# A change to a kernel

A Trainium2 kernel in raw Bass. Each change is traced through the code before it is run; then its result is given, and at the end why.

## The inputs

From the reference program:

~~~python
D_MODEL = 1024
BATCH = 1
SEQ = 512
DEPTH = 2
CHUNK = 64
Q_BLOCK = 128
CONV_K = 4
EPS = 1e-6
GLA_HEADS = 4
GLA_DK = 64
GLA_DV = 128
GLA_QK = GLA_HEADS * GLA_DK
GLA_WIDTH = GLA_HEADS * GLA_DV
GLA_GATE_RANK = 16
GLA_GATE_TEMP = 16.0
DIFF_HEADS = 4
DIFF_DH = 64
DIFF_DV = 2 * DIFF_DH
DIFF_QK = DIFF_HEADS * 2 * DIFF_DH
DIFF_WIDTH = DIFF_HEADS * DIFF_DV
MIX_WIDTH = GLA_WIDTH + DIFF_WIDTH
GLA_CONV_WIDTH = 2 * GLA_QK + GLA_WIDTH
SPLIT_SIZES = (GLA_QK, GLA_QK, GLA_WIDTH, GLA_GATE_RANK, GLA_WIDTH,
               DIFF_QK, DIFF_QK, DIFF_WIDTH, DIFF_WIDTH)
IN_WIDTH = 2 * GLA_QK + 2 * GLA_WIDTH + GLA_GATE_RANK + 2 * DIFF_QK + 2 * DIFF_WIDTH
DEPTH_2 = 1
CHUNK_2 = 128
A_WIDTH = D_MODEL
A_HEADS = 8
A_HEAD_DIM = A_WIDTH // A_HEADS
B_WIDTH = D_MODEL
B_GROUPS = 16
B_GROUP_DIM = B_WIDTH // B_GROUPS
CONV_WIDTH = 3
D_FF = ((8 * D_MODEL // 3 + 127) // 128) * 128
N_IN = 2 * A_WIDTH + 3 * B_WIDTH + 2 * D_MODEL
_drawn_inputs = setup_inputs
def setup_inputs(seed=0):
    out = dict(first_inputs(seed))
    for name, value in second_inputs(seed + 1).items():
        if name != "x":
            out[name + "_2"] = value
    return out
def setup_inputs(seed=0):
    import zlib
    import numpy as np
    out = dict(_drawn_inputs(seed))
    spreads = {}
    factors = {'norm_g': 7.128,
     'w_gk': 3.165,
     'b_gk': 8.0,
     'gla_norm_g': 8.0,
     'qn_g': 8.0,
     'kn_g': 8.0,
     'lam_q1': 5.909,
     'lam_k1': 4.574,
     'lam_q2': 4.798,
     'lam_k2': 6.183,
     'diff_norm_g': 8.0,
     'sgu_norm_2': 200.0,
     'sgu_b_2': 200.0,
     'ffn2_norm_2': 83.912,
     'ffn1_norm_2': 8.0,
     'ffn1_w_in_2': 2.867,
     'ffn1_w_out_2': 2.875,
     'mix_norm_2': 5.925}
    for name, (base, spread) in spreads.items():
        noise = np.random.default_rng([zlib.crc32(name.encode()), seed]).standard_normal(out[name].shape)
        drawn = base * np.exp(spread * noise) if base else spread * noise
        out[name] = __import__('jax').numpy.asarray(drawn.astype(out[name].dtype))
    for name, factor in factors.items():
        out[name] = (out[name] * factor).astype(out[name].dtype)
    return out
~~~

## The kernel

This version passes the check below. Parts that the changes do not touch are left out, as marked.

~~~python
import math
from contextlib import ExitStack
import numpy as np
import concourse.bass as bass
import concourse.mybir as mybir
F32 = mybir.dt.float32
F32R = mybir.dt.float32r
ALU = mybir.AluOpType
ACT = mybir.ActivationFunctionType
AX_X = mybir.AxisListType.X
P = 128
D = 1024
S = 512
KT = D // P
TB = S // P
EPS = 1e-6
LAYERS = 2
# ... lines 18 to 25 left out
D_FF = 2816
FT = D_FF // P
FH = FT // 2
CW = 16 * P
FW = FH * P
NEG = -1.0e30
L_CONV, L_Q, L_K, L_V, L_Z, L_OUT = 4, 2, 2, 2, 4, 4
L_UNITS = L_Q + L_K + L_V + L_CONV + L_Z + L_OUT
M_V, M_U, M_CX, M_GB, M_MERGE, M_OUT = 4, 4, 8, 4, 16, 4
# ... lines 35 to 52 left out
    after = {}
# ... lines 54 to 116 left out
def lam_init(l):
    return 0.8 - 0.6 * math.exp(-0.3 * l)
def build(nc, ins, out):
    ctx = ExitStack()
    with ctx:
        def sem(name):
            return ctx.enter_context(nc.semaphore(name))
# ... lines 124 to 127 left out
        def at(name, shape, dt, offset):
            n = 4 * int(np.prod(shape[1:]))
            assert offset + n <= top, (name, offset + n, top)
            return nc.alloc_sbuf_tensor_at(name, shape, dt, offset=offset, align_bytes=4)
        def sb(name, shape, dt=F32):
            n = (4 * int(np.prod(shape[1:])) + 31) // 32 * 32
            t = at(name, shape, dt, cursor[0])
            cursor[0] += n
            return t
        ps = ctx.enter_context(nc.psum_tensor("ps", [P, 8, 512], F32))
        x = sb("x", [P, KT, S])
        xh = sb("xh", [P, KT, S], F32R)
        xl = sb("xl", [P, KT, S], F32R)
        raw = [sb(f"raw{u}", [P, CW]) for u in range(2)]
        wh = [sb(f"wh{u}", [P, CW], F32R) for u in range(2)]
        wl = [sb(f"wl{u}", [P, CW], F32R) for u in range(2)]
        ones = sb("ones", [P, P])
        ident = sb("ident", [P, P])
        later = sb("later", [P, P])
        inchunk = sb("inchunk", [P, 2])
        inhalf = sb("inhalf", [P, 2])
        eps = sb("eps", [P, 3])
        sumsq = sb("sumsq", [P, S])
        sq = sb("sq", [P, 2, S])
        tmp = sb("tmp", [P, 2, S])
        diag = sq[:, 1].rearrange("p (b c) -> p b c", b=TB)
        norm_sd = sb("norm_sd", [P, TB])
        norm_r = sb("norm_r", [P, TB])
        mod = sb("mod", [P, LAYERS, 24])
        b_ada = sb("b_ada", [P, LAYERS, 24])
        norm_g = sb("norm_g", [P, LAYERS, KT])
        gains = sb("gains", [P, 4, KT])
        c_col = sb("c_col", [P, KT])
        c_act = sb("c_act", [P, KT])
        conv_w = sb("conv_w", [P, LAYERS, KT, CONV_K])
        conv2_w = sb("conv2_w", [P, KT, 3])
        sgu_g = sb("sgu_g", [P, KT])
        qk_g = sb("qk_g", [P, LAYERS, 2])
        qkg = sb("qkg", [P, LAYERS])
        lam_in = sb("lam_in", [P, LAYERS, 4, DK])
        lam_p = sb("lam_p", [P, LAYERS, 2, DK])
        lam_s = sb("lam_s", [P, LAYERS, 2])
# ... lines 170 to 175 stand in the diff
        wr_raw = sb("wr_raw", [P, LAYERS, KT, RANK])
        arena = cursor[0]
        def place(name, shape, dt=F32):
            n = (4 * int(np.prod(shape[1:])) + 31) // 32 * 32
            t = at(name, shape, dt, cursor[0])
# ... lines 181 to 214 left out
        states = at("states", [P, NCH, 2, 256], F32, arena)
        log_a = at("log_a", [P, TB, 256], F32, at_kf)
        decay = at("decay", [P, TB, 256], F32, at_kf + 4096)
        gv = at("gv", [P, TB, WIDTH], F32, at_p)
        soft = k_sq
        wr_h = at("wr_h", [P, KT, P], F32R, at_p)
        wr_l = at("wr_l", [P, KT, P], F32R, at_p + 4096)
        o_gla = at("o_gla", [P, TB, WIDTH], F32, at_conv + 4 * S * 4)
        o = (o_gla, o_diff)
        ada_late = [at(f"ada_late{n}", [P, 2 * D], F32, (at_zg, at_zg + 8 * D, at_v)[n]) for n in range(LATE_BUFS)]
        mix_h = [at(f"mix_h{g}", [P, HEADS, S], F32R, (arena, at_conv + KT * S * 4)[g]) for g in range(2)]
        mix_l = [at(f"mix_l{g}", [P, HEADS, S], F32R, (arena + HEADS * S * 4, at_conv + 12 * S * 4)[g]) for g in range(2)]
        cursor[0] = arena
        fh = place("fh", [P, FT, S], F32R)
        fl = place("fl", [P, FT, S], F32R)
        gate = place("gate", [P, 2, S])
        r_bc = place("r_bc", [P, S])
        cursor[0] = arena
# ... lines 233 to 245 stand in the diff
        bs = at("bs", [P, KT, P], F32, at_ml + 4096)
        v2_sq = at("v2_sq", [P, D], F32, at_ml + 8192)
        ss_v = at("ss_v", [P, 3, TB], F32, at_ml + 12288)
        gc = place("gc", [P, 2, S])
        tpad = place("tpad", [P, 2, S + 2])
        y = at("y", [P, KT, S], F32, arena)
# ... lines 252 to 255 left out
        tile_done = sem("tile_done")
        banks_free = [sem(f"banks_free{u}") for u in range(2)]
        small_in = sem("small_in")
# ... lines 259 to 286 left out
        diag_ready = sem("diag_ready")
        norm_bc = sem("norm_bc")
        tmp_ready = sem("tmp_ready")
        high_ready = sem("high_ready")
        low_ready = sem("low_ready")
# ... lines 292 to 297 stand in the diff
        q_ss = sem("q_ss")
        q_scaled = sem("q_scaled")
        k_var = sem("k_var")
        k_root = sem("k_root")
        q_root = sem("q_root")
# ... lines 303 to 339 left out
        m_vn = sem("m_vn")
        m_gc = sem("m_gc")
        m_prod = sem("m_prod")
        sgu_in = sem("sgu_in")
        sgu_mm = sem("sgu_mm")
        sgu_free = sem("sgu_free")
        m_sig = sem("m_sig")
        m_sig_used = sem("m_sig_used")
        y_ready = sem("y_ready")
        y_out = sem("y_out")
# ... lines 350 to 356 stand in the diff
        segments = []
        for l in range(LAYERS):
            segments += [(ins[f"layer{l}_stream"], L_UNITS, CW)]
        segments += [(ins["ffn1_in_stream"], FT, CW), (ins["ffn1_out_stream"], 2 * KT, FW),
                     (ins["mixer_stream"], M_UNITS, CW),
                     (ins["ffn2_in_stream"], FT, CW), (ins["ffn2_out_stream"], 2 * KT, FW)]
        CHUNKS = sum(count for _, count, _ in segments)
        small = [
            (gains, ins["gains"]),
            (conv_w, ins["conv_w"]), (conv2_w, ins["conv2_w"]), (sgu_g, ins["sgu_g"]), (qk_g, ins["qk_g"]),
            (wr_raw, ins["w_lr"]),
        ]
        N_SMALL = 16 * (len(small) + 3 + LAYERS)
        @block.sync
        def _(sp):
            sp.dma_start(c_col[:], ins["c_col"]).then_inc(c_in, 16)
            sp.dma_start(x[:], ins["x_t"]).then_inc(x_in, 16)
            for k in range(KT):
                sp.dma_start(ada_w[k][:], ins["w_ada"][0, k, :, 0:2 * D]).then_inc(ada_landed[k], 16)
                if k in (0, 5):
                    u = k // 5
                    sp.dma_start(raw[u][:], ins["layer0_stream"][u]).then_inc(raw_landed[u], 16)
# ... lines 379 to 398 left out
        def _(pool):
            nc.gpsimd.memset(ones[:], 1.0).then_inc(pool_step, 1)
            nc.gpsimd.memset(ident[:], 0.0).then_inc(pool_step, 1)
# ... lines 402 to 405 left out
            nc.gpsimd.affine_select(out=ident[:], in_=ident[:], compare_op=ALU.not_equal, fill=1.0, base=0,
# ... lines 407 to 409 left out
            def split(size, i, chunk, u):
                pool.wait_ge(w_high, i * 2 + (chunk + u + 1))
                nc.gpsimd.tensor_tensor(wl[u][:, 0:size], raw[u][:, 0:size], wh[u][:, 0:size].bitcast(F32),
# ... lines 413 to 421 left out
        def _(act):
            def small_loads():
                act.dma_start(b_ada[:], ins["b_ada"]).then_inc(mod_in, 16)
                act.dma_start(norm_g[:], ins["norm_g"]).then_inc(mod_in, 16)
                for dst, src in small:
# ... lines 427 to 433 stand in the diff
                    act.dma_start(wgk[RANK:RANK + 1, l], ins["b_gk"][l:l + 1]).then_inc(small_in, 16)
            chain = [0]
            def link(ins_):
                chain[0] += 1
                ins_.then_inc(act_step, 1)
                act.wait_ge(act_step, chain[0])
            def take_high(chunk, i=0):
                if isinstance(i, int) and chunk >= CHUNKS:
                    return
                u = chunk % 2
                act.wait_ge(raw_landed[u], i * 16 + (16 * (chunk // 2) + 16))
                nc.scalar.activation(wh[u][:], raw[u][:], ACT.Copy).then_inc(w_high, 1)
            act.wait_ge(c_in, 16)
            nc.scalar.activation(c_act[:], c_col[:], ACT.Silu).then_inc(c_ready, 1)
            act.wait_ge(pool_step, 5)
            nc.scalar.activation(c_wide[:, :, 0], c_col[:], ACT.Silu).then_inc(c_ready, 1)
# ... lines 450 to 473 left out
            def output_squares(n, unit, chunk, count, gain=None):
# ... lines 475 to 478 left out
                for j in range(count):
# ... lines 480 to 482 left out
                    act.wait_ge(tile_done, 2 * (unit + j + 1))
# ... lines 484 to 486 left out
            def norm(n, splits=True):
# ... lines 488 to 491 left out
                if n == 0:
# ... lines 493 to 495 left out
                    nc.scalar.activation(tmp[:, 0], ps[:, 4], ACT.Copy).then_inc(rows_copied, 1)
                    act.wait_ge(mod_ready, 1)
                    for k in range(KT):
                        act.wait_ge(xn_ready, k + 1)
                        nc.scalar.activation(xh[:, k], xn[:, k], ACT.Identity, bias=mod[:, 0, k:k + 1],
# ... lines 501 to 504 left out
                take_high(first + 1)
                if splits:
                    for k in range(KT):
                        high(f"norm{n}", k, xh[:, k])
            def high(name, k, dst):
                at_ = SPLIT0[name] + k
                act.wait_ge(tmp_ready, at_ + 1)
                nc.scalar.activation(dst, tmp[:, k % 2], ACT.Copy).then_inc(high_ready, 1)
            act.wait_ge(consts, N_CONST)
            squares(0)
            small_loads()
            for l in range(LAYERS):
                unit0 = UNIT0[f"layer{l}"]
                norm(l)
                def empty(stage, j, t):
# ... lines 520 to 529 stand in the diff
                        dst = q[:, 2 * j + t]
                    else:
# ... lines 532 to 537 stand in the diff
                    nc.scalar.activation(mix_h[g][:, :, tb * P:tb * P + P],
                                         ps[:, mix_bank(j)].rearrange("p (h c) -> p h c", h=4),
                                         ACT.Copy, scale=o_g[:, l, g:g + 1]).then_inc(mix_high, 1)
                def exps(s):
                    qb, h, n = step(s)
# ... lines 543 to 551 left out
                def copy_turned(s):
# ... lines 553 to 556 left out
                    nc.scalar.activation(attn_t[:, s % 2, 0:n], ps[:, 6, 0:n], ACT.Copy
                                         ).then_inc(at_copied, 1)
                def copy_o(s):
                    qb, h, _ = step(s)
                    act.wait_ge(pv_done, l * STEPS + s + 1)
                    nc.scalar.activation(o_diff[:, qb, h * P:h * P + P], ps[:, 7, 0:P],
                                         ACT.Copy, scale=rz[:, s % TB, 0:1]).then_inc(o_copied, 1)
                for stage, *at_ in ORDER:
# ... lines 565 to 567 left out
                    elif stage == "lr":
                        act.wait_ge(glr_done, l + 1)
                        nc.scalar.activation(glr[0:RANK], ps[0:RANK, 4], ACT.Copy).then_inc(glr_copied, 1)
# ... lines 571 to 576 left out
                    elif stage == "ada_rows":
                        if l == 0:
# ... lines 579 to 581 left out
                            nc.scalar.activation(sumsq[:], ps[:, 2], ACT.Copy).then_inc(late_rows, 1)
                    elif stage == "conv_act":
                        for m in at_[0]:
                            act.wait_ge(conv_done, l * KT + m + 1)
                            nc.scalar.activation(conv[:, m], conv[:, m], ACT.Silu).then_inc(conv_act, 1)
# ... lines 587 to 599 left out
                    elif stage == "turn_v":
                        tb = at_[0]
                        act.wait_ge(gv_turned, l * TB + tb + 1)
                        nc.scalar.activation(gv[:, tb], ps[:, 4 + tb % 2], ACT.Copy).then_inc(gv_ready, 1)
                    elif stage == "read_out":
                        tb = at_[0]
                        act.wait_ge(gla_o, l * TB + tb + 1)
                        nc.scalar.activation(o_gla[:, tb].rearrange("p (a b c) -> p a b c", a=2, b=2),
                                             ps[:, 6:8, 0:256].rearrange("p b (a c) -> p a b c", a=2),
                                             ACT.Copy).then_inc(gla_copied, 1)
# ... lines 610 to 620 left out
                    elif stage == "turn_keys":
                        for h in at_[0]:
                            act.wait_ge(k_turned, l * HEADS + h + 1)
                            nc.scalar.activation(kf[:, h], ps[:, 2 + h % 2], ACT.Copy).then_inc(kf_ready, 1)
# ... lines 625 to 634 left out
                    elif stage == "z_act":
# ... lines 636 to 642 left out
                        nc.scalar.activation(gates, gates, ACT.Silu).then_inc(z_act, 1)
# ... lines 644 to 649 left out
                out_unit = unit0 + L_UNITS - L_OUT
                output_squares(l + 1, out_unit, out_unit, L_OUT, gains[:, 0] if l == LAYERS - 1 else None)
            def ffn(name, n, late):
                norm(n, splits=not late)
                if late:
                    act.wait_ge(norm_bc, n + 1)
                    nc.scalar.activation(r_bc[:], ps[:, 7], ACT.Copy).then_inc(r_copied, 1)
# ... lines 657 to 659 left out
                with act.Fori(0, FT // 2) as i:
                    for u in range(2):
                        if late:
                            act.wait_ge(gate_scaled, i * 2 + (gate0 + u + 1))
                            nc.scalar.activation(gate[:, u], gate[:, u], ACT.Silu).then_inc(ff_gate, 1)
                        else:
                            act.wait_ge(tile_done, i * 4 + (2 * unit + 2 * u + 1))
                            act.wait_ge(tmp_ready, i * 2 + (split + u - 1))
                            nc.scalar.activation(gate[:, u], ps[:, 2 * u], ACT.Silu).then_inc(ff_gate, 1)
                        act.wait_ge(tile_done, i * 4 + (2 * unit + 2 * u + 2))
                        take_high(chunk + 2 + u, i)
                        act.wait_ge(tmp_ready, i * 2 + (split + u + 1))
# ... lines 672 to 675 left out
                for m in range(KT):
# ... lines 677 to 680 left out
                    act.wait_ge(tile_done, 2 * (unit + m + 1))
# ... lines 682 to 687 left out
            for j in range(M_V):
                for t in range(2):
                    act.wait_ge(tile_done, 2 * unit + 2 * j + t + 1)
# ... lines 691 to 695 left out
            act.dma_start(ws_t[:], ins["sgu_w_t"]).then_inc(sgu_in, 16)
            act.dma_start(bs[:].rearrange("p h q -> p (h q)"), ins["sgu_b"].to_broadcast([P, KT * P])
                          ).then_inc(sgu_in, 16)
            unit += M_V
            chunk += M_V
            with act.Fori(0, M_U // 2) as i:
                for u in range(2):
                    for t in range(2):
                        act.wait_ge(tile_done, i * 4 + (2 * unit + 2 * u + t + 1))
                        if t:
                            take_high(chunk + u + 2, i)
                        nc.scalar.activation(u2[:, bass.ds(i * 4 + (2 * u + t), 1)],
# ... lines 708 to 714 left out
            with act.Fori(0, M_CX // 2) as i:
                for u in range(2):
                    act.wait_ge(tile_done, i * 4 + (2 * unit + 2 * u + 1))
                    act.wait_ge(m_prod, i * 2 + (u + 1))
                    nc.scalar.activation(gc[:, u], ps[:, 2 * u], ACT.Copy).then_inc(m_gc, 1)
                    act.wait_ge(tile_done, i * 4 + (2 * unit + 2 * u + 2))
# ... lines 721 to 733 stand in the diff
                for t in range(2):
                    act.wait_ge(tile_done, 2 * unit + 4 * j + t + 1)
                    if t:
                        take_high(chunk + 2 * j + 2)
                    if j:
# ... lines 739 to 741 left out
                act.sem_inc(banks_free[0], 2)
                act.wait_ge(tile_done, 2 * unit + 4 * j + 4)
                take_high(chunk + 2 * j + 3)
                high("merge", j, mh[:, j])
# ... lines 746 to 748 left out
            ffn("ffn2", 4, True)
            norm(5, splits=False)
        @block.tensor
        def _(pe):
            def products(bank_ap, wt, xk, first, last):
                (w0, w1), (x0, x1) = wt, xk
                nc.tensor.matmul(bank_ap, w0, x0, start=first, stop=False)
                nc.tensor.matmul(bank_ap, w0, x1, start=False, stop=False)
                return nc.tensor.matmul(bank_ap, w1, x0, start=False, stop=last)
            def claim(i, unit, u):
                pe.wait_ge(banks_free[u], i * 2 + (unit + 2))
            def chunk_ready(i, chunk, u):
                pe.wait_ge(w_ready, i * 2 + (chunk + u + 1))
            def feature_unit(i, unit, chunk, u, moving):
# ... lines 763 to 774 stand in the diff
                for k in range(KT):
                    w = slice(k * 256, k * 256 + 256)
                    nc.tensor.matmul(dst, xh[:, k, cols], wh[u][:, w], start=(k == 0), stop=False)
                    nc.tensor.matmul(dst, xl[:, k, cols], wh[u][:, w], start=False, stop=False)
                    last = nc.tensor.matmul(dst, xh[:, k, cols], wl[u][:, w], start=False,
                                            stop=(k == KT - 1))
                return last
            def token_unit(i, unit, chunk, u):
                claim(i, unit, u)
                chunk_ready(i, chunk, u)
                for tb in range(TB):
                    last = token_block(u, tb, 2 * u)
                    if tb % 2:
                        last.then_inc(tile_done, 1)
            def first_feature_unit(unit, chunk, moving, low0, sums_of=None):
                claim(0, unit, 0)
                chunk_ready(0, chunk, 0)
                for k in range(KT):
                    if sums_of is not None and k == KT // 2:
                        norm_sums(sums_of)
                    pe.wait_ge(low_ready, low0 + k + 1)
                    for t in range(2):
                        cols = slice((t * KT + k) * P, (t * KT + k + 1) * P)
                        last = products(ps[:, t], (wh[0][:, cols], wl[0][:, cols]),
                                        (moving[0][:, k], moving[1][:, k]), k == 0, k == KT - 1)
                        if k == KT - 1:
                            last.then_inc(tile_done, 1)
            def first_token_unit(unit, chunk, low0):
                claim(0, unit, 0)
                chunk_ready(0, chunk, 0)
                for k in range(KT):
                    pe.wait_ge(low_ready, low0 + k + 1)
                    w = slice(k * 256, k * 256 + 256)
                    for tb in range(TB):
                        cols = slice(tb * P, tb * P + P)
# ... lines 810 to 815 left out
                        if k == KT - 1 and tb % 2:
                            last.then_inc(tile_done, 1)
            def units(count, unit, chunk, body):
                with pe.Fori(0, count // 2) as i:
                    for u in range(2):
                        body(i, unit, chunk, u)
            both_x = [(xh, xl), (xh, xl)]
# ... lines 823 to 858 left out
            for l in range(LAYERS):
# ... lines 860 to 874 left out
                def part(stage, j, p):
# ... lines 876 to 885 left out
                    if stage in ("conv", "q"):
                        for k in range(half * KT // 2, (half + 1) * KT // 2):
                            cols = slice((t * KT + k) * P, (t * KT + k + 1) * P)
# ... lines 889 to 892 left out
                    if half:
                        last.then_inc(tile_done, 1)
                out_unit = unit0 + L_UNITS - L_OUT
# ... lines 896 to 902 left out
                def first_out(u, t, ks):
                    for k in ks:
                        cols = slice((t * KT + k) * P, (t * KT + k + 1) * P)
# ... lines 906 to 908 left out
                    if ks[-1] == KT - 1:
                        last.then_inc(tile_done, 1)
# ... lines 911 to 966 left out
                for stage, *at_ in ORDER:
# ... lines 968 to 972 left out
                    elif stage == "ada_turn":
                        if l == 0:
# ... lines 975 to 977 left out
                            for i in range(TB):
                                last = nc.tensor.transpose(ps[:, 3, i * P:i * P + P], sumsq[:, i * P:i * P + P],
                                                           ident[:])
                            last.then_inc(late_cols, 1)
                    elif stage == "lr":
                        pe.wait_ge(lr_w, l + 1)
                        for k in range(KT):
# ... lines 985 to 992 stand in the diff
                                                    start=True, stop=True)
                        last.then_inc(gate_mm, 1)
                    elif stage == "decay":
                        pe.wait_ge(loga_ready, l + 1)
# ... lines 997 to 1006 left out
                    elif stage == "turn_k":
                        pe.wait_ge(conv_act, l * KT + 4)
                        pe.wait_ge(decay_exp, 2 * l + 2)
                        for tb in range(TB):
                            for p in range(2):
                                c0 = (tb % 2) * 256 + p * P
                                last = nc.tensor.transpose(ps[:, 6 + tb // 2, c0:c0 + P],
                                                           conv[:, 2 + p, tb * P:tb * P + P], ident[:])
# ... lines 1015 to 1041 left out
                    elif stage == "turn_keys":
# ... lines 1043 to 1046 left out
                        for h in at_[0]:
                            if h >= 2:
                                pe.wait_ge(kf_ready, l * HEADS + h - 1)
                            for tb in range(TB):
                                last = nc.tensor.transpose(ps[:, 2 + h % 2, tb * P:tb * P + P],
                                                           k_tok[:, tb, h * P:h * P + P], ident[:])
# ... lines 1053 to 1063 left out
                            pv(s - 3)
                        if s < STEPS:
                            score(s)
                    elif stage == "mix":
                        turn_output(at_[0])
# ... lines 1069 to 1080 stand in the diff
                first_out(1, 1, gla)
                pe.wait_ge(mix_low, (l + 1) * 8)
                for u in range(2):
                    for t in range(2):
                        first_out(u, t, range(HEADS, KT))
# ... lines 1086 to 1088 left out
            def ffn(name, n, late):
                unit, chunk = UNIT0[name], CHUNK0[name]
                if late:
                    first_feature_unit(unit, chunk, (xh, xl), SPLIT0[f"norm{n}"], n)
                    norm_spread(n)
                else:
                    norm(n)
                    first_feature_unit(unit, chunk, (xh, xl), SPLIT0[f"norm{n}"])
                feature_unit(0, unit, chunk, 1, both_x)
                with pe.Fori(1, FT // 2) as i:
                    for u in range(2):
                        feature_unit(i, unit, chunk, u, both_x)
                unit += FT
                chunk += FT
                def output_tile(i, m, low0=None):
                    claim(i, unit, m)
                    for half in range(2):
                        pe.wait_ge(w_ready, i * 4 + (chunk + 2 * m + half + 1))
                        for kk in range(FH):
                            k = half * FH + kk
                            if low0 is not None:
                                pe.wait_ge(low_ready, low0 + k + 1)
                            cols = slice(kk * P, kk * P + P)
                            last = products(ps[:, 2 * m], (wh[half][:, cols], wl[half][:, cols]),
                                            (fh[:, k], fl[:, k]), k == 0, k == FT - 1)
                        if half == 0:
                            last.then_inc(half_used, 1)
                    last.then_inc(tile_done, 2)
                output_tile(0, 0, low0=SPLIT0[name])
# ... lines 1118 to 1124 left out
            first_token_unit(unit, chunk, SPLIT0["norm3"])
            token_unit(0, unit, chunk, 1)
            with pe.Fori(1, M_V // 2) as i:
                for u in range(2):
                    token_unit(i, unit, chunk, u)
            unit += M_V
            chunk += M_V
# ... lines 1132 to 1151 stand in the diff
                feature_unit(i, unit, chunk, 1, [(ah, al), (bh, bl)])
            unit += M_MERGE
            chunk += M_MERGE
            merged = [(mh, ml), (mh, ml)]
            first_feature_unit(unit, chunk, (mh, ml), SPLIT0["merge"])
            feature_unit(0, unit, chunk, 1, merged)
            with pe.Fori(1, M_OUT // 2) as i:
                for u in range(2):
                    feature_unit(i, unit, chunk, u, merged)
            ffn("ffn2", 4, True)
            norm(5)
        @block.vector
        def _(dve):
            chain = [0]
            def link(ins_):
                chain[0] = chain[0] + 1
                ins_.then_inc(dve_step, 1)
                dve.wait_ge(dve_step, chain[0])
            def low(name, k, dst, hi):
                at_ = SPLIT0[name] + k
                dve.wait_ge(high_ready, at_ + 1)
                nc.vector.tensor_tensor(dst, tmp[:, k % 2], hi.bitcast(F32), ALU.subtract).then_inc(low_ready, 1)
            def tmp_free(name, k):
                at_ = SPLIT0[name] + k
                if at_ >= 2:
                    dve.wait_ge(low_ready, at_ - 1)
            def add_square(n, m):
# ... lines 1179 to 1186 left out
                if m == KT - 2:
                    dve.wait_ge(sq_used, at_ + 1)
                    dve.sem_inc(sumsq_ready, 1)
            def norm_head(n):
                dve.wait_ge(norm_root, n + 1)
                dve.sem_inc(sq_used, 1)
# ... lines 1193 to 1196 left out
            def norm(n, gain, shift=None):
# ... lines 1198 to 1200 left out
                for k in range(KT):
# ... lines 1202 to 1208 left out
                    if shift is None:
                        nc.vector.scalar_tensor_tensor(out=tmp[:, k % 2], in0=x[:, k],
                                                       scalar=gain[:, k:k + 1], in1=ps[:, 7],
                                                       op0=ALU.mult, op1=ALU.mult).then_inc(tmp_ready, 1)
                    else:
                        link(nc.vector.tensor_tensor(tmp[:, k % 2], x[:, k], ps[:, 7], ALU.mult))
                        nc.vector.tensor_scalar(tmp[:, k % 2], tmp[:, k % 2], gain[:, k:k + 1],
                                                shift[:, k:k + 1], ALU.mult, ALU.add).then_inc(tmp_ready, 1)
# ... lines 1217 to 1220 left out
            def raw_low(n, gain, m):
                dve.wait_ge(high_ready, SPLIT0[f"norm{n}"] + m + 1)
                nc.vector.scalar_tensor_tensor(out=xl[:, m], in0=x[:, m], scalar=gain[:, m:m + 1],
                                               in1=xh[:, m].bitcast(F32), op0=ALU.mult, op1=ALU.subtract
                                               ).then_inc(low_ready, 1)
            def residual(n, unit, scale_of, whole_unit, late=False, gain=None):
                for m in range(KT):
# ... lines 1228 to 1233 left out
                    dve.wait_ge(tile_done, 2 * (unit + j) + (2 if whole_unit else t + 1))
# ... lines 1235 to 1242 left out
                    dve.sem_inc(banks_free[u], 2 if whole_unit else 1)
# ... lines 1244 to 1246 left out
            for u in range(2):
                dve.sem_inc(banks_free[u], 2)
# ... lines 1249 to 1281 left out
            def first_low(k):
                dve.wait_ge(high_ready, k + 1)
                nc.vector.tensor_tensor(xl[:, k], tmp[:, k % 2], xh[:, k].bitcast(F32), ALU.subtract
                                        ).then_inc(low_ready, 1)
# ... lines 1286 to 1293 left out
            modulation(0, slice(0, 16), ada_columns(5))
            scale_gain(0)
            dve.sem_inc(mod_ready, 1)
            dve.wait_ge(xn_ready, KT)
            for k in range(KT):
                if k >= 2:
                    dve.wait_ge(low_ready, k - 1)
                nc.vector.tensor_scalar(tmp[:, k % 2], xn[:, k], mod[:, 0, 8 + k:9 + k], mod[:, 0, k:k + 1],
                                        ALU.mult, ALU.add).then_inc(tmp_ready, 1)
                if k:
                    dve.wait_ge(tmp_ready, k)
                    first_low(k - 1)
            dve.wait_ge(tmp_ready, KT)
            first_low(KT - 1)
            rank_zeros()
            dve.wait_ge(small_in, N_SMALL)
            nc.vector.tensor_tensor(qkg[:], qk_g[:, :, 0], qk_g[:, :, 1], ALU.mult).then_inc(dve_step, 1)
            nc.vector.tensor_tensor(lam_p[:], lam_in[:, :, 0:4:2], lam_in[:, :, 1:4:2], ALU.mult
                                    ).then_inc(dve_step, 1)
            chain[0] += 2
            dve.wait_ge(dve_step, chain[0])
            rank_weights(0)
# ... lines 1316 to 1323 stand in the diff
                conv_zeros()
                if l == 0:
                    dve.wait_ge(lam_exp, 1)
                    for ll in range(LAYERS):
                        link(nc.vector.scalar_tensor_tensor(out=neglam[:, ll:ll + 1], in0=lam_e[:, ll, 1:2],
                                                            scalar=-lam_init(ll), in1=lam_e[:, ll, 0:1],
                                                            op0=ALU.add, op1=ALU.subtract))
# ... lines 1331 to 1333 left out
                def head_sums(g, tb):
                    o_sq = conv[:, 2 + tb % 2]
                    link(nc.vector.tensor_tensor(o_sq, o[g][:, tb], o[g][:, tb], ALU.mult))
                    link(nc.vector.tensor_reduce(ss_o[:, g, tb],
                                                 o_sq.rearrange("p (h d) -> p h d", d=P), AX_X, ALU.add))
                def gated_r(g, tb):
                    heads = o[g][:, tb].rearrange("p (h d) -> p h d", d=P)
                    link(nc.vector.tensor_tensor(heads, heads,
                                                 r_o[:, g, tb].unsqueeze(2).to_broadcast([P, HEADS, P]), ALU.mult))
                def gated_z(g, tb):
                    dve.wait_ge(z_act, 2 * l + g + 1)
                    if g:
                        copied("z", L_Z - 1, tb // 2)
# ... lines 1347 to 1356 left out
                def combine(s):
# ... lines 1358 to 1362 left out
                    nc.vector.scalar_tensor_tensor(out=prob[:, s % 2, 0:n], in0=ps[:, 3 + 2 * (s % 2), 0:n],
                                                   scalar=share[:, s % 2], in1=prob[:, s % 2, 0:n],
                                                   op0=ALU.mult, op1=ALU.add).then_inc(attn_ready, 1)
                def mix_lows(j):
# ... lines 1367 to 1369 left out
                    nc.vector.scalar_tensor_tensor(out=mix_l[g][:, :, tb * P:tb * P + P],
                                                   in0=ps[:, mix_bank(j)].rearrange("p (h c) -> p h c", h=4),
                                                   scalar=o_g[:, l, g:g + 1], in1=hi.bitcast(F32),
                                                   op0=ALU.mult, op1=ALU.subtract).then_inc(mix_low, 1)
                for stage, *at_ in ORDER:
                    if stage == "ada_turn":
                        if l == 0:
                            dve.wait_ge(late_cols, at_[0] + 1)
                            if at_[0] == 0:
                                modulation(0, slice(16, 24), ada_columns(3)[:, 0:2])
                                modulation(1, slice(0, 8), ada_columns(3)[:, 2:4])
                            else:
# ... lines 1382 to 1387 stand in the diff
                        link(nc.vector.tensor_scalar(conv[:, m], u_in[:, m, 0:S], conv_w[:, l, m, 0:1], None,
                                                     ALU.mult))
                        for j in range(1, CONV_K):
                            ins_ = nc.vector.scalar_tensor_tensor(
                                out=conv[:, m], in0=u_in[:, m, j:j + S], scalar=conv_w[:, l, m, j:j + 1],
                                in1=conv[:, m], op0=ALU.mult, op1=ALU.add)
# ... lines 1394 to 1422 left out
                    elif stage == "gla_ss":
                        dve.wait_ge(gla_copied, l * TB + at_[0] + 1)
                        head_sums(0, at_[0])
                        if at_[0] == TB - 1:
                            dve.sem_inc(o_var, 1)
# ... lines 1428 to 1435 left out
                    elif stage == "k_sums":
# ... lines 1437 to 1442 left out
                        if j:
                            dve.sem_inc(k_var, 1)
# ... lines 1445 to 1463 left out
                    elif stage == "diff_ss":
# ... lines 1465 to 1467 left out
                        if qb == 0:
                            dve.sem_inc(o_var, 1)
# ... lines 1470 to 1486 left out
            def ffn(name, n, gain, late=False):
                if late:
                    for k in range(KT):
                        dve.wait_ge(low_ready, SPLIT0[f"norm{n}"] + k + 1)
                        dve.sem_inc(tmp_ready, 1)
# ... lines 1492 to 1496 left out
                with dve.Fori(0, FT // 2) as i:
                    for u in range(2):
                        if late:
                            dve.wait_ge(tile_done, i * 4 + (2 * unit + 2 * u + 1))
                            dve.wait_ge(tmp_ready, i * 2 + (split + u - 1))
# ... lines 1502 to 1504 left out
                        dve.wait_ge(tile_done, i * 4 + (2 * unit + 2 * u + 2))
                        dve.wait_ge(low_ready, i * 2 + (split + u - 1))
                        nc.vector.tensor_tensor(tmp[:, u], ps[:, 2 * u + 1], gate[:, u], ALU.mult
                                                ).then_inc(tmp_ready, 1)
                        dve.wait_ge(tmp_ready, i * 2 + (split + u + 1))
                        dve.sem_inc(banks_free[u], 2)
                        dve.wait_ge(high_ready, i * 2 + (split + u + 1))
                        nc.vector.tensor_tensor(fl[:, bass.ds(i * 2 + u, 1)], tmp[:, u:u + 1],
                                                fh[:, bass.ds(i * 2 + u, 1)].bitcast(F32), ALU.subtract
                                                ).then_inc(low_ready, 1)
# ... lines 1515 to 1521 left out
            dve.sem_inc(m_prod, 2)
            for u in range(2):
                dve.wait_ge(banks_free[u], emptied(unit + 3, 1))
            for tb in range(TB):
                link(nc.vector.tensor_tensor(v2_sq[:], v2[:, tb], v2[:, tb], ALU.mult))
                link(nc.vector.tensor_reduce(ss_v[:, 0, tb:tb + 1], v2_sq[:], AX_X, ALU.add))
            dve.sem_inc(m_root_in, 1)
# ... lines 1529 to 1532 left out
            dve.sem_inc(m_vn, 1)
            unit += M_V + M_U
            for j in range(M_CX):
                u = j % 2
                dve.wait_ge(m_gc, j + 1)
                dve.wait_ge(tile_done, 2 * (unit + j) + 2)
                link(nc.vector.tensor_tensor(tpad[:, u, 1:S + 1], ps[:, 2 * u + 1], gc[:, u], ALU.mult))
                dve.sem_inc(banks_free[u], 2)
                dve.sem_inc(m_prod, 1)
                link(nc.vector.tensor_scalar(cv[:, j], tpad[:, u, 0:S], conv2_w[:, j, 0:1], None, ALU.mult))
                for tap in (1, 2):
                    link(nc.vector.scalar_tensor_tensor(out=cv[:, j], in0=tpad[:, u, tap:tap + S],
                                                        scalar=conv2_w[:, j, tap:tap + 1], in1=cv[:, j],
# ... lines 1546 to 1572 stand in the diff
                dve.wait_ge(tile_done, 2 * unit + 4 * j + 4)
                tmp_free("merge", j)
                for t in range(2):
                    link(nc.vector.tensor_tensor(gc[:, t], ps[:, 2 + t], gc[:, t], ALU.mult))
                dve.sem_inc(banks_free[1], 2)
                nc.vector.tensor_tensor(tmp[:, j % 2], gc[:, 0], gc[:, 1], ALU.add).then_inc(tmp_ready, 1)
                dve.wait_ge(tmp_ready, SPLIT0["merge"] + j + 1)
                dve.sem_inc(m_sig_used, 2)
                low("merge", j, ml[:, j], mh[:, j])
            unit += M_MERGE
            residual(4, unit, lambda m: 1.0, False, gain=gains[:, 2])
            ffn("ffn2", 4, gains[:, 2], True)
# ... lines 1585 to 1604 left out
def kernel(x, c, w_ada, b_ada, norm_g, w_in, conv_w, w_gk, b_gk, gla_norm_g, qn_g, kn_g, lam_q1, lam_k1,
# ... lines 1606 to 1628 left out
    at, cols = 0, {}
    for name, n in (("gq", 256), ("gk", 256), ("gv", 512), ("lr", RANK), ("gz", 512), ("dq", 512),
                    ("dk", 512), ("dv", 512), ("dz", 512)):
        cols[name] = slice(at, at + n)
# ... lines 1633 to 1650 left out
    ins = {name: nc.dram_tensor(name, a.shape, F32, kind="ExternalInput").ap() for name, a in arrays.items()}
# ... lines 1652 to 1655 left out
~~~

## The check

Each version is built for the chip and then run in the instruction-level simulator with its race detector on. The run must end, and the outputs must be finite and agree with the reference within bounds. A version can fail by a data race, a semaphore race, a deadlock, NaN or inf, wrong values, a read of memory that it has not written, or a refusal by the build. The simulator fills memory that was never written with NaN and refuses most reads of bytes that still belong to an earlier tile.

## Change 1, to the kernel above

~~~diff
--- before.py
+++ after.py
@@ -170,6 +170,7 @@
         lam_e = sb("lam_e", [P, LAYERS, 2])
         neglam = sb("neglam", [P, LAYERS])
         o_g = sb("o_g", [P, LAYERS, 2])
+        o_rows = sb("o_rows", [2 * LAYERS, P])
         c_wide = sb("c_wide", [P, KT, 32])
         wgk = sb("wgk", [RANK + 1, LAYERS, GLA_QK])
         glr = sb("glr", [32, S])
@@ -233,13 +234,13 @@
         at_v2 = cursor[0]
         v2 = place("v2", [P, TB, D])
         u2 = place("u2", [P, KT, S])
-        bh = at("bh", [P, KT, S], F32R, at_v2)
+        mh = at("mh", [P, KT, S], F32R, at_v2)
         bl = at("bl", [P, KT, S], F32R, at_v2 + KT * S * 4)
         ah = place("ah", [P, KT, S], F32R)
         al = place("al", [P, KT, S], F32R)
         at_m = cursor[0]
         cv = place("cv", [P, KT, S])
-        mh = at("mh", [P, KT, S], F32R, at_m)
+        bh = at("bh", [P, KT, S], F32R, at_m)
         at_ml = cursor[0]
         ml = place("ml", [P, KT, S], F32R)
         ws_t = at("ws_t", [P, KT, P], F32, at_ml)
@@ -292,6 +293,8 @@
         lr_w = sem("lr_w")
         glr_done = sem("glr_done")
         glr_copied = sem("glr_copied")
+        og_turned = sem("og_turned")
+        og_ready = sem("og_ready")
         conv_done = sem("conv_done")
         conv_act = sem("conv_act")
         q_sq = sem("q_sq")
@@ -350,7 +353,7 @@
         SPLIT0 = {}
         n = 0
         for name, count in (("norm0", 8), ("norm1", 8), ("norm2", 8), ("ffn1", FT), ("norm3", 8),
-                            ("sgu", 8), ("gb", 8), ("merge", 8), ("norm4", 8), ("ffn2", FT)):
+                            ("sgb", 2 * 8), ("merge", 8), ("norm4", 8), ("ffn2", FT)):
             SPLIT0[name] = n
             n += count
         block = ctx.enter_context(nc.Block())
@@ -427,7 +430,7 @@
                     act.dma_start(dst[:], src).then_inc(small_in, 16)
                 act.dma_start(lam_in[:], ins["lam"].to_broadcast([P, LAYERS * 4 * DK])
                               .rearrange("p (l a d) -> p l a d", l=LAYERS, a=4)).then_inc(small_in, 16)
-                act.dma_start(o_g[:], ins["o_g"].rearrange("o (l a d) -> (o d) l a", l=LAYERS, a=2), allow_slow_non_contiguous=True
+                act.dma_start(o_rows[:], ins["o_g"].rearrange("o (r d) -> (o r) d", r=2 * LAYERS)
                               ).then_inc(small_in, 16)
                 act.dma_start(wgk[0:RANK], ins["w_gk"]).then_inc(small_in, 16)
                 for l in range(LAYERS):
@@ -520,10 +523,11 @@
                     unit = unit0 + PART0[stage] + j
                     u = unit % 2
                     act.wait_ge(tile_done, 2 * unit + t + 1)
-                    if t:
+                    last = (stage, j) == ("z", L_Z - 1)
+                    if t and not last:
                         take_high(unit + 2)
                     bank = ps[:, t]
-                    func = ACT.Silu if (stage, j) == ("z", L_Z - 1) else ACT.Copy
+                    func = ACT.Silu if last else ACT.Copy
                     if stage == "conv":
                         dst = u_in[:, 2 * j + t, CONV_K - 1:]
                     elif stage == "q":
@@ -532,6 +536,8 @@
                         dst = {"k": k_tok, "v": v, "z": zg}[stage][:, 2 * t:2 * t + 2, 256 * j:256 * j + 256]
                         bank = bank.rearrange("p (b c) -> p b c", b=2)
                     nc.scalar.activation(dst, bank, func).then_inc(banks_free[u], 1)
+                    if t and last:
+                        take_high(unit + 2)
                 def mix_highs(j):
                     g, tb = j // TB, j % TB
                     act.wait_ge(o_turned, l * 8 + j + 1)
@@ -721,13 +727,12 @@
                     take_high(chunk + u + 2, i)
             unit += M_CX
             chunk += M_CX
-            for h in range(KT):
-                high("sgu", h, ah[:, h])
-            for j in range(M_GB):
-                high("gb", 2 * j, bh[:, 2 * j])
-                act.wait_ge(tile_done, 2 * (unit + j + 1))
-                take_high(chunk + j + 2)
-                high("gb", 2 * j + 1, bh[:, 2 * j + 1])
+            for m in range(KT):
+                high("sgb", 2 * m, ah[:, m])
+                if m % 2:
+                    act.wait_ge(tile_done, 2 * (unit + m // 2 + 1))
+                    take_high(chunk + m // 2 + 2)
+                high("sgb", 2 * m + 1, bh[:, m])
             unit += M_GB
             chunk += M_GB
             for j in range(KT):
@@ -763,12 +768,13 @@
                 claim(i, unit, u)
                 chunk_ready(i, chunk, u)
                 for t in range(2):
-                    mh_, ml_ = moving[t]
-                    for k in range(KT):
-                        cols = slice((t * KT + k) * P, (t * KT + k + 1) * P)
-                        last = products(ps[:, 2 * u + t], (wh[u][:, cols], wl[u][:, cols]),
-                                        (mh_[:, k], ml_[:, k]), k == 0, k == KT - 1)
-                    last.then_inc(tile_done, 1)
+                    feature_tile(u, t, moving[t])
+            def feature_tile(u, t, moving):
+                for k in range(KT):
+                    cols = slice((t * KT + k) * P, (t * KT + k + 1) * P)
+                    last = products(ps[:, 2 * u + t], (wh[u][:, cols], wl[u][:, cols]),
+                                    (moving[0][:, k], moving[1][:, k]), k == 0, k == KT - 1)
+                last.then_inc(tile_done, 1)
             def token_block(u, tb, bank):
                 cols = slice(tb * P, tb * P + P)
                 dst = ps[:, bank + tb // 2, (tb % 2) * 256:(tb % 2) * 256 + 256]
@@ -985,8 +991,13 @@
                             last = products(ps[:, 4], (wr_h[:, k], wr_l[:, k]), (xh[:, k], xl[:, k]),
                                             k == 0, k == KT - 1)
                         last.then_inc(glr_done, 1)
+                        if l == 0:
+                            pe.wait_ge(small_in, N_SMALL)
+                            nc.tensor.transpose(ps[:, 5, 0:2 * LAYERS], o_rows[:], ident[0:2 * LAYERS, 0:2 * LAYERS]
+                                                ).then_inc(og_turned, 1)
                     elif stage == "gate":
                         pe.wait_ge(glr_copied, l + 1)
+                        pe.wait_ge(og_ready, 1)
                         for tb in range(TB):
                             last = nc.tensor.matmul(ps[:, 4 + tb // 2, (tb % 2) * 256:(tb % 2) * 256 + 256],
                                                     glr[0:RANK + 1, tb * P:tb * P + P], wgk[:, l],
@@ -1069,12 +1080,13 @@
                 pe.wait_ge(mix_low, l * 8 + TB)
                 for u in range(2):
                     claim(0, out_unit, u)
-                    chunk_ready(0, out_unit, u)
+                chunk_ready(0, out_unit, 0)
                 gla = range(HEADS)
                 first_out(0, 0, gla)
                 first_out(0, 1, gla)
                 turn_output(4)
                 turn_output(5)
+                chunk_ready(0, out_unit, 1)
                 first_out(1, 0, gla)
                 turn_output(6)
                 turn_output(7)
@@ -1132,20 +1144,26 @@
             units(M_U + M_CX, unit, chunk, lambda i, a, b, u: feature_unit(i, a, b, u, both_x))
             unit += M_U + M_CX
             chunk += M_U + M_CX
-            pe.wait_ge(m_vn, 1)
-            pe.wait_ge(sgu_in, 32)
-            for h in range(KT):
+            def gate_block(h):
                 if h >= 2:
                     pe.wait_ge(sgu_free, h - 1)
                 for c in range(TB):
                     last = nc.tensor.matmul(ps[:, 4 + h % 2, c * P:c * P + P], v2[:, c, h * P:h * P + P],
                                             ws_t[:, h], start=True, stop=True)
                 last.then_inc(sgu_mm, 1)
-            units(M_GB, unit, chunk, lambda i, a, b, u: feature_unit(i, a, b, u, both_x))
+            pe.wait_ge(m_vn, 1)
+            pe.wait_ge(sgu_in, 32)
+            for j in range(M_GB):
+                i, u = j // 2, j % 2
+                claim(i, unit, u)
+                chunk_ready(i, chunk, u)
+                for t in range(2):
+                    gate_block(2 * j + t)
+                    feature_tile(u, t, (xh, xl))
             unit += M_GB
             chunk += M_GB
             feature_unit(0, unit, chunk, 0, both_x)
-            pe.wait_ge(low_ready, SPLIT0["gb"] + KT)
+            pe.wait_ge(low_ready, SPLIT0["sgb"] + 2 * KT)
             feature_unit(0, unit, chunk, 1, [(ah, al), (bh, bl)])
             with pe.Fori(1, M_MERGE // 2) as i:
                 feature_unit(i, unit, chunk, 0, both_x)
@@ -1316,8 +1334,6 @@
             link(nc.vector.tensor_scalar(qkg[:], qkg[:], DK ** -0.5, None, ALU.mult))
             nc.vector.tensor_reduce(lam_s[:], lam_p[:], AX_X, ALU.add).then_inc(lam_ready, 1)
             for l in range(LAYERS):
-                link(nc.vector.tensor_scalar(o_g[:, l, 1:2], o_g[:, l, 1:2], 1.0 - lam_init(l), None, ALU.mult))
-            for l in range(LAYERS):
                 unit0 = UNIT0[f"layer{l}"]
                 if l:
                     norm(l, mod[:, l, 8:16], mod[:, l, 0:8])
@@ -1382,6 +1398,14 @@
                                 modulation(1, slice(8, 24), ada_columns(3))
                                 scale_gain(1)
                             dve.sem_inc(late_mod, 1)
+                    elif stage == "lr":
+                        if l == 0:
+                            dve.wait_ge(og_turned, 1)
+                            link(nc.vector.tensor_copy(o_g[:].rearrange("p l a -> p (l a)"), ps[:, 5, 0:2 * LAYERS]))
+                            for ll in range(LAYERS):
+                                link(nc.vector.tensor_scalar(o_g[:, ll, 1:2], o_g[:, ll, 1:2], 1.0 - lam_init(ll),
+                                                             None, ALU.mult))
+                            dve.sem_inc(og_ready, 1)
                     elif stage == "conv":
                         m = at_[0]
                         copied("conv", m // 2, m % 2)
@@ -1546,27 +1570,24 @@
                                                         op0=ALU.mult, op1=ALU.add))
             unit += M_CX
             dve.wait_ge(sgu_in, 32)
-            for h in range(KT):
-                dve.wait_ge(sgu_mm, h + 1)
-                tmp_free("sgu", h)
+            for m in range(KT):
+                dve.wait_ge(sgu_mm, m + 1)
+                tmp_free("sgb", 2 * m)
                 link(nc.vector.scalar_tensor_tensor(
-                    out=tmp[:, h % 2].rearrange("p (c q) -> p c q", c=TB),
-                    in0=ps[:, 4 + h % 2].rearrange("p (c q) -> p c q", c=TB), scalar=sgu_g[:, h:h + 1],
-                    in1=bs[:, h].unsqueeze(1).to_broadcast([P, TB, P]), op0=ALU.mult, op1=ALU.add))
+                    out=tmp[:, 0].rearrange("p (c q) -> p c q", c=TB),
+                    in0=ps[:, 4 + m % 2].rearrange("p (c q) -> p c q", c=TB), scalar=sgu_g[:, m:m + 1],
+                    in1=bs[:, m].unsqueeze(1).to_broadcast([P, TB, P]), op0=ALU.mult, op1=ALU.add))
                 dve.sem_inc(sgu_free, 1)
-                nc.vector.tensor_tensor(tmp[:, h % 2], tmp[:, h % 2], u2[:, h], ALU.mult).then_inc(tmp_ready, 1)
-                if h:
-                    low("sgu", h - 1, al[:, h - 1], ah[:, h - 1])
-            low("sgu", KT - 1, al[:, KT - 1], ah[:, KT - 1])
-            for m in range(KT):
+                nc.vector.tensor_tensor(tmp[:, 0], tmp[:, 0], u2[:, m], ALU.mult).then_inc(tmp_ready, 1)
                 u, t = m // 2 % 2, m % 2
                 dve.wait_ge(tile_done, 2 * (unit + m // 2) + t + 1)
-                tmp_free("gb", m)
-                nc.vector.tensor_tensor(tmp[:, m % 2], ps[:, 2 * u + t], cv[:, m], ALU.mult
+                tmp_free("sgb", 2 * m + 1)
+                nc.vector.tensor_tensor(tmp[:, 1], ps[:, 2 * u + t], cv[:, m], ALU.mult
                                         ).then_inc(tmp_ready, 1)
-                dve.wait_ge(tmp_ready, SPLIT0["gb"] + m + 1)
+                dve.wait_ge(tmp_ready, SPLIT0["sgb"] + 2 * m + 2)
                 dve.sem_inc(banks_free[u], 1)
-                low("gb", m, bl[:, m], bh[:, m])
+                low("sgb", 2 * m, al[:, m], ah[:, m])
+                low("sgb", 2 * m + 1, bl[:, m], bh[:, m])
             unit += M_GB
             for j in range(KT):
                 dve.wait_ge(m_sig, 2 * j + 2)
~~~

### Trace

1. Hunks in diff order.
- `o_rows` [4, 128], 512 bytes per partition.
- `mh` moves to `at_v2` (the bytes of `v2`); `bh` moves to `at_m` (the bytes of `cv`).
- Semaphores `og_turned` and `og_ready`.
- `SPLIT0`: "sgu" 8 and "gb" 8 become "sgb" 16.
- The `o_g` DMA now fills `o_rows` with contiguous rows.
- ACT `empty`: the last z unit's `take_high` comes after its activation.
- ACT gating loop: interleaved highs.
- PE: `feature_tile` factored out; a transpose into bank 5 in "lr"; `og_ready` wait in "gate"; a later `chunk_ready(0, out_unit, 1)`; gate blocks interleaved with feature tiles.
- DVE: `o_g` scaling moves into "lr"; the sgu and gb loops merge.

2. Does `o_rows` still fit? Through `tmp` the cursor is 110176: 98304 for x, xh, xl, raw, wh and wl, then 1536 + 96 + 2048 + 4096 + 4096. From `norm_sd` to `o_g` it reaches 114528. With `o_rows` 115040, `c_wide` 116064, `wgk` 118112, `glr` 120160, `wr_raw` 121184, which is `arena`. The mixer adds six 16384-byte buffers, 4096 for `gc` and 4128 for `tpad`: 227712. The Trainium skill gives 224 KiB active, 229376 bytes, so 1664 remain if `top` is that figure. The definition of `top` and the layer buffers are left out. The old kernel already reached 227200, so `top` is not the 208 KiB figure. A refusal over 512 bytes cannot be shown, and some risk remains.

3. Is `o_g` the same data? `o_g` was `(l a d)` read as d, l, a. Now row r = 2l + a holds d = 0..127. The transpose gives `ps[d, 5, r]`, and `tensor_copy` into `"p l a -> p (l a)"` restores d, l, a. Operand `o_rows` [4, 128] with `ident[0:4, 0:4]` gives [128, 4]; all start at partition 0, and the output is 4 fp32 words in one bank. `N_SMALL` is unchanged: 6 + 3 + 2 transfers, and `o_rows` replaces `o_g` one for one. PE waits the full count, so no partial DMA count can pass.

4. Who else uses bank 5 around "lr"? `modulation(0, slice(0, 16), ada_columns(5))` on DVE looks like a reader of bank 5. It stands before `rank_weights(0)`, and PE waits `lr_w` before the lr products and the transpose. The incrementing line of `lr_w` is left out; `rank_weights(0)` follows the modulation on DVE's queue and its weights are what `lr_w` announces. The next printed bank 5 writer is "gate", which waits `og_ready`, raised after the linked copy and the two linked scalings. ACT's copy of `glr` reads bank 4, not 5.

5. Can DVE's "lr" stage block the rest? It waits `og_turned`, from PE's own "lr" stage, which needs `lr_w`, the split inputs and `small_in`; DVE work for those precedes the loop, and ACT issues the small loads before its layer loop. The full `ORDER` is left out, but PE stages ahead of "lr" would need a DVE stage after it to make a cycle, and no printed line shows one. Layer 1 skips the copy, and `og_ready` stays at 1, so its gate passes.

6. Is `o_g` read before it is made? ACT reads it in `mix_highs` after `o_turned`, raised by PE after "gate", which waited `og_ready`. DVE reads it in `mix_lows`, after its own links. The removed DVE loop had no wait of its own beyond its links.

7. ACT `empty`, last z unit: with t = 1, `tile_done` is still awaited before the activation, and `take_high(unit + 2)` follows on the same queue. Thus `wh[u]` is overwritten only after both tiles of the unit are done. On PE, `first_out(0, ...)` uses slot 0, after `chunk_ready(0, out_unit, 0)`; the first use of slot 1, `first_out(1, 0, gla)`, has the moved wait directly before it. `turn_output(4)` and `(5)` read neither weight slot.

8. Counts in the merged loop. `SPLIT0["sgb"]` = 8+8+8+22+8 = 54; "merge" is 70, as before. Every slot base stays even.
- m = 0: DVE waits `sgu_mm` 1 and `low_ready` 53, writes `tmp[:, 0]`, links, raises `sgu_free` to 1, multiplies by `u2[:, 0]` (`tmp_ready` 55). It then waits for tile 0 and `low_ready` 54, writes `tmp[:, 1]` (56), waits 56, frees the bank, and runs low 54 and 55.
- ACT: high 54 waits 55; high 55 waits 56. For m = 0 no tile wait stands between them, so both lows can run.
- m = 3: DVE waits `low_ready` 59, so index 58, the prior user of `tmp[:, 0]`, is finished; then 60 covers index 59 in `tmp[:, 1]`. The lows themselves waited the highs, so ACT's reads are finished too.
- m = 7: `tmp_ready` 70, lows 68 and 69 end at `low_ready` 70, exactly the wait `SPLIT0["sgb"] + 2 * KT`.

9. Is there a cycle among PE, DVE and ACT? PE j = 0 runs blocks 0 and 1 with no `sgu_free` wait and tiles 0 and 1. At j = 1, block 2 waits `sgu_free` 1 (DVE m = 0, before its tile wait); block 3 waits 2, needing DVE to finish m = 0, whose tile 0 was issued long before. At j = 2 the claim on slot 0 needs DVE m = 0 and 1; `chunk_ready` needs `take_high(chunk + 2)`, done by ACT at m = 1 after high 56 and `tile_done` of unit 0. ACT then does high 57. At j = 3, block 7 waits 6, DVE m = 5, whose tile is in unit 2. Each dependency points backward. The first claim waits only on the CX stage, which needs no gate block.

10. PSUM: gate blocks use banks 4 and 5, tiles banks 0 to 3. Block h rewrites bank 4 + h % 2 only after `sgu_free` h - 1, which means DVE has read block h - 2. Tiles keep the claim protocol.

11. Does `bh[:, m]` over `cv[:, m]` destroy data? DVE reads `cv[:, m]` in the instruction that raises `tmp_ready` to 54 + 2m + 2; ACT writes `bh[:, m]` after that value. `bl[:, m]` overlays `u2[:, m]`: DVE waits the same `tmp_ready` value, past the `u2` read, before writing. Later columns are distinct bytes.

12. Does `mh` over `v2` meet a late read? `v2` is last read by gate block 7. ACT writes `mh[:, j]` after merge tiles are done on PE, whose matmuls complete in program order. `ah`, `al`, `bh` and `bl`, still read by later merge units, are disjoint from `mh`. `y` and `fh` start at `arena` like `mh`: `fh` comes after the ffn2 units, behind the output units that read `mh`, and `y` after that.

13. Weighing: no race, stale count or cycle was found. The riskiest new access is ACT writing `bh[:, m]` onto `cv[:, m]`, closed by the `tmp_ready` wait in `high("sgb", 2 * m + 1, bh[:, m])`. Left over are the unseen `top` and `ORDER`, with a build refusal or an unseen bank 5 user as remote alternatives. The forecast is that the version will pass.

Verdict before the run: it passes the check (chance of passing: 88 in 100).

### Result

The version passed the check.

## Why change 1 passed

A near version failed with a data race:

~~~text
RaceCondition: Single-core race (core 0)
WRITE(bh_143) without proper synchronization with prior op READ(v2_141) which is PE instruction #5790, but this WRITE is only synchronized with PE instructions through #5789.
Prior Instruction I-6746 :  PE Matmult out=[dt.float32@ps_set+2560:[[4096, 128], [1, 128]]] in=[dt.float32@ws_t_150_set+128:[[1024, 128], [1, 128]], dt.float32@v2_141_set+128:[[4096, 128], [1, 128]]] start_tensor_calc=True stop_tensor_calc=True tile_size=(128, 128) tile_position=(0, 0) 
[cut]
~~~

From that version to this one:

~~~diff
--- before.py
+++ after.py
@@ -235,5 +235,5 @@
         v2 = place("v2", [P, TB, D])
         u2 = place("u2", [P, KT, S])
-        bh = at("bh", [P, KT, S], F32R, at_v2)
+        mh = at("mh", [P, KT, S], F32R, at_v2)
         bl = at("bl", [P, KT, S], F32R, at_v2 + KT * S * 4)
         ah = place("ah", [P, KT, S], F32R)
@@ -241,5 +241,5 @@
         at_m = cursor[0]
         cv = place("cv", [P, KT, S])
-        mh = at("mh", [P, KT, S], F32R, at_m)
+        bh = at("bh", [P, KT, S], F32R, at_m)
         at_ml = cursor[0]
         ml = place("ml", [P, KT, S], F32R)
~~~

The riskiest effect of interleaving is that ACT writes `bh[:, m]` while `gate_block` still has `v2` to read. The deciding line is `bh = at("bh", [P, KT, S], F32R, at_m)`: `bh` lies on `cv`. DVE reads `cv[:, m]` in the multiply that raises `tmp_ready`, and `high("sgb", 2 * m + 1, bh[:, m])` waits for that count: 56 at m = 0.

`mh` takes the bytes of `v2`. ACT writes `mh[:, j]` only after `act.wait_ge(tile_done, 2 * unit + 4 * j + 4)`. Those merge tiles follow gate block 7 on PE, and the Trainium skill's TensorE page says that matmuls complete in program order.

The near version keeps `bh` at `at_v2`. The message names the read: `ws_t` and `v2` offsets of 128 mean h = 1, c = 0, and PSUM offset 2560 is bank 5. So the read belongs to gate block 1, which PE issues after tile 0. The write is likely `bh[:, 0]`: its wait chain covers tile 0, likely ending at #5789, but not #5790. Its 2048 bytes cover half of `v2[:, 0]`, the h = 1 slice included.

The rule, from the message and the code, is that an overlaying write must be ordered, here by a wait, after every reader of the old bytes. The near version on a chip: not run.

The trace in hindsight. The forecast was right. Steps 11 and 12 decided it: `bh` on `cv` is ordered by `tmp_ready`, and `mh` on `v2` by the merge tiles behind gate block 7. They did not spell out that `bh` left on `v2` would race, which the near run shows. 

The recount agrees: 227712 bytes with 1664 below 229376, counting from zero, and "sgb" from 54 to 70. Step 2 rested on the left-out `top` and starting cursor, steps 4 and 5 on the left-out `lr_w` increment, bank 5 users and `ORDER`. The pass settles, for this checker, that the build accepts the space and that no bank 5 race or cycle is reported.

To carry over. When two loops are merged so that one loop's outputs appear before the other's reads are over, list for each write into an overlaid buffer the last reader of the bytes it covers, and find the wait that puts the write after it.
